# A change to a kernel

A Trainium2 kernel in Tile. Each change is traced through the code before it is run; then its result is given, and at the end why.

## The inputs

From the reference program:

~~~python
D_MODEL = 2048
BATCH = 1
SEQ = 512
DEPTH = 1
CHUNK = 64
D_MIX = D_MODEL
D_CONV = D_MIX // 2
CONV_GROUPS = 8
CONV_WIDTH = 3
D_GLA_V = D_MIX - D_CONV
GLA_HEADS = 4
GLA_DV = D_GLA_V // GLA_HEADS
GLA_DK = GLA_DV // 2
D_GLA_K = GLA_HEADS * GLA_DK
GATE_RANK = 16
GATE_NORMALIZER = 16.0
D_FF = 4 * D_MODEL
EPS = 1e-6
IN_SIZES = (D_CONV, D_CONV, D_CONV, D_GLA_K, D_GLA_K, D_GLA_V, D_GLA_V, GATE_RANK)
D_IN = sum(IN_SIZES)
kernel_name = "hymba_conv_gla_sqrelu_block"
_drawn_inputs = setup_inputs
def setup_inputs(seed: int = 0) -> dict:
    key = jax.random.key(seed)
    ks = jax.random.split(key, 14)
    f32 = jnp.float32
    nrm = lambda k, shape, s: jax.random.normal(k, shape, f32) * s
    gain = lambda k, shape: 1.0 + 0.02 * jax.random.normal(k, shape, f32)
    return {
        "x": jax.random.normal(ks[0], (BATCH, SEQ, D_MODEL), f32),
        "norm1_g": gain(ks[1], (DEPTH, D_MODEL)),
        "w_in": nrm(ks[2], (DEPTH, D_MODEL, D_IN), D_MODEL ** -0.5),
        "w_gate_up": nrm(ks[3], (DEPTH, GATE_RANK, D_GLA_K), GATE_RANK ** -0.5),
        "b_gate": nrm(ks[4], (DEPTH, D_GLA_K), 0.1),
        "conv_w": nrm(ks[5], (DEPTH, D_CONV, CONV_WIDTH), CONV_WIDTH ** -0.5),
        "conv_norm_g": gain(ks[6], (DEPTH, D_CONV)),
        "gla_norm_g": gain(ks[7], (DEPTH, GLA_DV)),
        "w_out": nrm(ks[8], (DEPTH, D_MIX, D_MODEL), D_MIX ** -0.5),
        "norm2_g": gain(ks[9], (DEPTH, D_MODEL)),
        "w_ff1": nrm(ks[10], (DEPTH, D_MODEL, D_FF), D_MODEL ** -0.5),
        "w_ff2": nrm(ks[11], (DEPTH, D_FF, D_MODEL), D_FF ** -0.5),
        "norm_f_g": gain(ks[12], (D_MODEL,)),
    }
def setup_inputs(seed=0):
    import zlib
    import numpy as np
    out = dict(_drawn_inputs(seed))
    spreads = {}
    factors = {'b_gate': 3.608,
     'conv_norm_g': 4.672,
     'gla_norm_g': 7.89,
     'norm2_g': 3.511,
     'norm_f_g': 2.913}
    for name, (base, spread) in spreads.items():
        noise = np.random.default_rng([zlib.crc32(name.encode()), seed]).standard_normal(out[name].shape)
        drawn = base * np.exp(spread * noise) if base else spread * noise
        out[name] = __import__('jax').numpy.asarray(drawn.astype(out[name].dtype))
    for name, factor in factors.items():
        out[name] = (out[name] * factor).astype(out[name].dtype)
    return out
~~~

## The kernel

This version passes the check below. Parts that the changes do not touch are left out, as marked.

~~~python
from contextlib import ExitStack, nullcontext
import concourse.bass as bass
import concourse.tile as tile
from concourse import mybir
from concourse.masks import make_identity
from concourse._compat import with_exitstack
F32 = mybir.dt.float32
F32R = mybir.dt.float32r
AF = mybir.ActivationFunctionType
ALU = mybir.AluOpType
PSUM = bass.MemoryType.PSUM
P = 128
SEQ = 512
D = 2048
NT = SEQ // P
KT = D // P
D_CONV = 1024
NG = 8
HEADS = 4
DK = 128
DV = 256
CHUNK = 64
NCHUNK = SEQ // CHUNK
RANK = 16
D_FF = 4 * D
EPS = 1e-6
UNIT = 1056
HALF = SEQ // 2
NPAIR = D_FF // (2 * P)
FORMS = (1, 5, 7, 3, 6, 2, 4)
RAWS = 4
ORDERS = ((1, 3, 2, 5, 7, 6, 4), (1, 6, 5, 3, 7, 2, 4))
NPRE = 2
Q0, K0, V0, O0, A0 = 3072, 3584, 4096, 5120, 6144
@with_exitstack
def hymba_kernel(
    ctx, tc, x, x_t, w_low, w_v, w_pairs, w_feat, w_gate, conv_w, conv_g, g1, g2, gla_g, gf,
    w_out, w_out_tail, w_ff1, w_ff2, w_ff2_short, w_ff2_last, out,
):
    nc = tc.nc
    V, S, T, G = nc.vector, nc.scalar, nc.tensor, nc.gpsimd
    const = ctx.enter_context(tc.tile_pool(name="const", bufs=1))
    act = ctx.enter_context(tc.tile_pool(name="act", bufs=1))
    wp = ctx.enter_context(tc.tile_pool(name="wp", bufs=2))
    front = ctx.enter_context(ExitStack())
    ps = front.enter_context(tc.tile_pool(name="ps", bufs=1, space=PSUM))
    def bank(name, tag="mm"):
        return ps.tile([P, 512], F32, name=name, tag=tag, bufs={"mm": 4, "aux": 2, "one": 2}[tag])
    def const_tile(name, shape, dt=F32):
        return const.tile(shape, dt, name=name, tag=name)
    last_cast = [None]
    def unit(src, n, name, pieces=1, before=None):
        raw = wp.tile([P, UNIT], F32, name=f"raw_{name}", tag="raw", bufs=RAWS)
        hi = wp.tile([P, UNIT], F32R, name=f"hi_{name}", tag="hi", bufs=3)
        lo = wp.tile([P, UNIT], F32R, name=f"lo_{name}", tag="lo", bufs=3)
        m = n // pieces
        for p in range(pieces):
# ... lines 58 to 64 left out
    def mm3(dst, l, r, start, stop):
        T.matmul(dst, l[0], r[0], start=start, stop=False)
        T.matmul(dst, l[0], r[1], start=False, stop=False)
        T.matmul(dst, l[1], r[0], start=False, stop=stop)
    def slot(name, i, shape):
        return act.tile(shape, F32R, name=name, tag=f"s{i}")
    pair_tiles = {}
    def parts(name, kt):
        if kt % 2 == 0 or (name, kt // 2) not in pair_tiles:
            pair_tiles[name, kt // 2] = [
                slot(f"{name}{p}_{kt // 2}", kt // 2 + 8 * n, [P, 2, SEQ]) for n, p in enumerate("hl")
            ]
        return [t[:, kt % 2, :] for t in pair_tiles[name, kt // 2]]
    def split_scaled(src, g, name, kt):
        hi, lo = parts(name, kt)
        S.activation(hi, src, AF.Copy, scale=g)
        V.scalar_tensor_tensor(out=lo, in0=src, scalar=g, in1=hi.bitcast(F32), op0=ALU.mult, op1=ALU.subtract)
        return hi, lo
    def split(src, name, kt, into=None):
        hi, lo = into or parts(name, kt)
        S.copy(hi, src)
        V.tensor_tensor(out=lo, in0=src, in1=hi.bitcast(F32), op=ALU.subtract)
        return hi, lo
    def rsqrt_of(dst, a, pool, name):
        t = pool.tile(list(a.shape), F32, name=f"t_{name}", tag=f"rs_t{a.shape[1]}", bufs=1)
        if a.shape[1] == SEQ:
            S.activation(dst, a, AF.Abs_reciprocal_sqrt)
            S.activation(t, dst, AF.Square)
            V.scalar_tensor_tensor(out=t, in0=t, scalar=-0.5, in1=a, op0=ALU.mult, op1=ALU.mult)
            V.scalar_tensor_tensor(out=dst, in0=t, scalar=1.5, in1=dst, op0=ALU.add, op1=ALU.mult)
            return
        S.activation(dst, a, AF.Sqrt)
        V.reciprocal(dst, dst)
        V.scalar_tensor_tensor(out=t, in0=dst, scalar=-0.5, in1=dst, op0=ALU.mult, op1=ALU.mult)
        V.tensor_tensor(out=t, in0=t, in1=a, op=ALU.mult)
        V.scalar_tensor_tensor(out=dst, in0=t, scalar=1.5, in1=dst, op0=ALU.add, op1=ALU.mult)
    def rsqrt_of_sum(dst, last, rest, n, pool, name):
        a, b, t = (pool.tile([P, 1], F32, name=f"{q}_{name}", tag=f"rl{q}") for q in "abt")
        V.tensor_reduce(out=a, in_=rest, op=ALU.add, axis=mybir.AxisListType.X)
        mean_eps(a, a, n)
        V.tensor_scalar_mul(b, a, -0.5)
        S.activation(dst, last, AF.Sqrt, bias=a, scale=1.0 / n)
        V.scalar_tensor_tensor(out=b, in0=last, scalar=-0.5 / n, in1=b, op0=ALU.mult, op1=ALU.add)
        V.reciprocal(dst, dst)
        V.scalar_tensor_tensor(out=t, in0=dst, scalar=b, in1=dst, op0=ALU.mult, op1=ALU.mult)
        V.scalar_tensor_tensor(out=dst, in0=t, scalar=1.5, in1=dst, op0=ALU.add, op1=ALU.mult)
    def sum_parts(dst, w, hl):
        T.matmul(dst, w, hl[0], start=True, stop=False)
        T.matmul(dst, w, hl[1], start=False, stop=True)
    def mean_eps(a, ss, n):
        V.tensor_scalar(out=a, in0=ss, scalar1=1.0 / n, scalar2=EPS, op0=ALU.mult, op1=ALU.add)
    g1t = const_tile("g1t", [P, KT])
    nc.scalar.dma_start(g1t, g1)
# ... lines 118 to 122 left out
    g2t = const_tile("g2t", [P, KT])
    cgt = const_tile("cgt", [P, NG])
    cwt = const_tile("cwt", [P, 3 * NG])
    for t, s in ((g2t, g2), (cgt, conv_g), (cwt, conv_w)):
        nc.gpsimd.dma_start(t, s)
    glag = const_tile("glag", [P, 2])
    nc.gpsimd.dma_start(glag, gla_g)
    S.mul(glag, glag, float(DK) ** -0.5)
    r1 = const_tile("r1", [P, NT])
# ... lines 132 to 138 left out
    G.affine_select(
        out=later, in_=later, pattern=[[-1, P]], compare_op=ALU.is_gt, fill=0.0,
        base=0, channel_multiplier=1,
    )
    V.memset(later[CHUNK:, :CHUNK], 0.0)
# ... lines 144 to 148 left out
    V.memset(block[CHUNK:, 1:2], 1.0 / 16.0)
    def feature_major(wsrc, src, name, hook=None):
        b = bank(f"fm_{name}")
        for kt in range(KT):
            if kt % 8 == 0:
                h, l = unit(wsrc[:, kt * P : (kt + 8) * P], 1024, f"{name}_{kt}")
            c = slice(kt % 8 * P, (kt % 8 + 1) * P)
            mm3(b, (h[:, c], l[:, c]), src[kt], kt == 0, kt == KT - 1)
            if hook:
                hook(kt)
        return b
    def token_major(src, wsrc, w0, nunit, ncol, ktu, name, put, hook=None, before=None, ready=(), ahead=None):
        bs = [bank(f"tm_{name}{i}") for i in range(NT)]
        last = nunit * ktu - 1
        for j in range(nunit):
# ... lines 164 to 167 left out
            for i in range(NT):
                t = slice(i * P, (i + 1) * P)
                for m in range(ktu):
                    kt = j * ktu + m
                    c = slice(m * ncol, (m + 1) * ncol)
                    mm3(bs[i][:, :ncol], (src[kt][0][:, t], src[kt][1][:, t]), (h[:, c], l[:, c]), kt == 0, kt == last)
            if hook:
                hook(j)
        if ahead:
            ahead()
# ... lines 178 to 180 left out
    def load_quarters(src, i0, n, name, order=(0, 1, 2, 3)):
        raws = [None] * 4
        for q in order:
            raw = wp.tile([P, UNIT], F32, name=f"raw_{name}{q}", tag="raw", bufs=RAWS)
            nc.sync.dma_start(raw[:, :n], src[i0 + q])
            raws[q] = raw[:, :n]
        return raws
    last_low = [None]
    def split_w(src, n, name, own=None, tag="own", bufs=1):
        if own is None:
            hi = wp.tile([P, UNIT], F32R, name=f"hi_{name}", tag="hi", bufs=3)
            lo = wp.tile([P, UNIT], F32R, name=f"lo_{name}", tag="lo", bufs=3)
        else:
            hi, lo = (
                own.tile([P, n], F32R, name=f"{e}_{name}", tag=tag if bufs > 1 else f"{tag}{e}", bufs=bufs)
                for e in ("hi", "lo")
            )
        S.copy(hi[:, :n], src)
        last_low[0] = V.tensor_tensor(out=lo[:, :n], in0=src, in1=hi[:, :n].bitcast(F32), op=ALU.subtract)
        return hi, lo
    def plus(in0, in1, n, name, into=None):
        w = into
        if w is None:
            w = sums[-1].tile([P, 1024], F32, name=f"w_{name}", tag="w", bufs=2)[:, :n]
        V.tensor_tensor(out=w, in0=in0, in1=in1, op=ALU.add)
        return w
    def block_forms(src, i0, n, name, order=(0, 1, 2, 3)):
        b12, b11, b21, b22 = load_quarters(src, i0, n, name, order)
        w = {}
        def parts_of(f, *own):
            if f in (5, 6) and 1 not in w:
                w[1] = plus(b11, b12, n, f"{name}5")
                w["early"] = f == 6
            if f == 6:
                w[3] = plus(w[1], b21, n, f"{name}6", None if w["early"] else w[1])
            if f == 4:
                w[4] = plus(w[3], b22, n, f"{name}4", w[3])
            if f == 7:
                w[7] = plus(b11, b21, n, f"{name}7")
            v = {1: b12, 3: b21, 2: b22, 5: w.get(1), 6: w.get(3), 4: w.get(4), 7: w.get(7)}[f]
            return split_w(v, n, f"{name}{f}", *own)
        return parts_of
    keep = front.enter_context(ExitStack())
    kp = keep.enter_context(tc.tile_pool(name="kp", bufs=1))
    kk = kp.tile([P, NT, 512], F32, name="kk", tag="kk")
    alow = kp.tile([P, NT, RANK], F32, name="alow", tag="alow")
    ss1 = kp.tile([P, NT, 2], F32, name="ss1", tag="ss1")
    a1 = kp.tile([P, NT], F32, name="a1", tag="a1")
    r1sq = kp.tile([P, NT], F32, name="r1sq", tag="r1sq")
    def along_free(dst, col, factor, name, pool):
        b = bank(f"{name}_ps", "one")
        d = None
        for i in range(NT + 1):
            if i:
                T.matmul(b[:, (i - 1) * P : i * P], onesg, d, start=True, stop=True)
            if i < NT:
                d = pool.tile([P, P], F32, name=f"{name}_d{i}", tag="diag", bufs=1)
                V.tensor_scalar_mul(d, ident, col[:, i : i + 1])
                yield
        S.activation(dst, b, AF.Copy, scale=factor)
    v_keep = [tc.dram_tile([P, NT, DV], F32, name=f"v_keep{h}") for h in range(HEADS)]
    og_keep = [tc.dram_tile([P, 2, SEQ], F32, name=f"og_keep{h}") for h in range(HEADS)]
    q_keep = [tc.dram_tile([P, 2, SEQ], F32, name=f"q_keep{h}") for h in range(HEADS // 2)]
    cb_keep = [tc.dram_tile([P, 2, SEQ], F32, name=f"cb_keep{h}") for h in range(NG // 2)]
    ch_keep = [[tc.dram_tile([P, 2, SEQ], F32, name=f"{n}_keep{h}") for h in range(NPRE // 2)] for n in ("cc", "ch")]
    u = []
    w_ready = []
    yt = [None] * KT
    banks_taken = [0]
    def next_bank(name):
        tag = ("mm", "mm", "mm", "mm", "aux", "aux", "one", "one")[banks_taken[0] % 8]
        banks_taken[0] += 1
        return bank(name, tag)
    with tc.tile_pool(name="mb", bufs=1) as mb:
        sums.append(mb)
        uforms = [{} for _ in range(KT // 2)]
        xp = [None] * (KT // 2)
        def x_pair(p):
            tag = ("b4", "b4", "w")[p % 3]
            xp[p] = mb.tile([P, 2, SEQ], F32, name=f"xt_{p}", tag=tag, bufs={"b4": 4, "w": 2}[tag])
            return xp[p]
        def load_u(p):
            part = x_pair(p)
            nc.sync.dma_start(part, x_t[:, 2 * p : 2 * p + 2, :])
            for m in range(2):
                S.activation(part[:, m, :], part[:, m, :], AF.Copy, scale=g1t[:, 2 * p + m : 2 * p + m + 1])
                u.append(parts("u", 2 * p + m))
            hi, lo = pair_tiles["u", p]
            S.copy(hi, part)
            V.tensor_tensor(out=lo, in0=part, in1=hi.bitcast(F32), op=ALU.subtract)
        def load_first(kt):
            part = (xp[kt // 2] if kt % 2 else x_pair(kt // 2))[:, kt % 2, :]
            nc.sync.dma_start(part, x_t[:, kt, :])
            u.append(split_scaled(part, g1t[:, kt : kt + 1], "u", kt))
        def u_forms(p):
            b = xp[p].rearrange("p a (b c) -> p (a b) c", b=2)
            t75, t63 = (
                mb.tile([P, 2, HALF], F32, name=f"uf{n}_{p}", tag=("q", "t", "x", "v")[p % 2 * 2 + n]) for n in range(2)
# ... lines 279 to 284 left out
            hi, lo = (mb.tile([P, 4, HALF], F32R, name=f"U{q}{p}", tag=f"U{q}{p}") for q in "hl")
# ... lines 286 to 325 left out
        def norm1():
            for i in range(NT):
                for c in range(2):
                    xi = mb.tile([P, D // 2], F32, name=f"x_{i}{c}", tag="b4", bufs=4)
                    nc.gpsimd.dma_start(xi, x[i * P : (i + 1) * P, c * (D // 2) : (c + 1) * (D // 2)])
                    S.activation(xi, xi, AF.Square, accum_out=ss1[:, i, c : c + 1])
                    yield
            V.tensor_reduce(out=a1, in_=ss1, op=ALU.add, axis=mybir.AxisListType.X)
            mean_eps(a1, a1, D)
            rsqrt_of(r1, a1, mb, "r1")
            V.tensor_tensor(out=r1sq, in0=r1, in1=r1, op=ALU.mult)
            yield from along_free(r1b, r1, float(P), "r1b", mb)
        steps1 = norm1()
        def project_v(n):
            dst = {}
            had = {}
            def value(f, name, in1, kind):
                t = mb.tile([P, 2, HALF], F32, name=f"{name}_{n}", tag=name)
                V.tensor_tensor(out=t, in0=dst[f].rearrange("p (a b) -> p a b", a=2), in1=in1, op=kind)
                had[name] = t
            def block(f, q, in1, kind):
                t = mb.tile([P, 2, HALF], F32, name=f"c{q}_{n}", tag="b4", bufs=4)
                V.tensor_tensor(out=t, in0=dst[f].rearrange("p (a b) -> p a b", a=2), in1=in1, op=kind)
                nc.gpsimd.dma_start(v_keep[2 * n + q % 2][:, q // 2 * 2 : q // 2 * 2 + 2, :], t)
            for grp in range(2):
                forms = block_forms(w_v, 4 * (2 * n + grp), 1024, f"v{n}{grp}", (0, 2, 3, 1) if grp == 0 else (0, 1, 2, 3))
                for f in ORDERS[grp]:
                    hi, lo = forms(f)
                    if f not in dst:
                        while len(dst) > 1 and later_copies:
                            later_copies.pop(0)()
# ... lines 357 to 371 left out
                    if f == 1:
                        had["q"] = mb.tile([P, 2, HALF], F32, name=f"q_{n}", tag="q")
# ... lines 374 to 389 left out
        for _ in steps1:
            pass
        def feature_pair(g, name):
            forms = block_forms(w_pairs, 4 * g, 1024, name)
            def product(f, dst, start):
                hi, lo = forms(f)
                for p in range(KT // 2):
                    c = slice(p * P, (p + 1) * P)
                    sh, sl = uforms[p][f]
                    for m, (l, r) in enumerate(((hi, sh), (hi, sl), (lo, sh))):
                        T.matmul(
                            dst[:, :HALF], l[:, c], r, start=start and p == m == 0,
                            stop=p == KT // 2 - 1 and m == 2, skip_group_check=True,
                        )
            def half(tag):
                return mb.tile([P, HALF], F32, name=f"{tag}_{name}", tag=tag)
            ba, bc, bd, bb, be = (next_bank(f"{k}_{name}") for k in "acdbe")
            y = mb.tile([P, 2, SEQ], F32, name=f"y_{name}", tag="b4", bufs=4)
            product(1, ba, True)
            q1 = half("q")
            S.copy(q1, ba[:, :HALF])
            product(5, bc, True)
            q5 = half("x")
            S.copy(q5, bc[:, :HALF])
            product(7, bd, True)
            product(3, bc, False)
            product(6, bb, True)
            u_ = half("t")
            V.tensor_tensor(out=u_, in0=bb[:, :HALF], in1=q1, op=ALU.subtract)
            v_ = half("v")
            V.tensor_tensor(out=v_, in0=bd[:, :HALF], in1=u_, op=ALU.add)
            V.tensor_tensor(out=y[:, 0, :HALF], in0=bc[:, :HALF], in1=u_, op=ALU.add)
            V.tensor_tensor(out=y[:, 0, HALF:], in0=q5, in1=v_, op=ALU.add)
            product(2, ba, False)
            product(4, be, True)
            S.copy(y[:, 1, :HALF], ba[:, :HALF])
            V.tensor_tensor(out=y[:, 1, HALF:], in0=be[:, :HALF], in1=v_, op=ALU.subtract)
            return y
        def times_r1(y):
            V.tensor_tensor(
                out=y, in0=y, in1=r1b.rearrange("p (a b) -> p a b", a=1).to_broadcast([P, 2, SEQ]), op=ALU.mult
            )
        for g in range(HEADS):
            y = feature_pair(g, f"og{g}")
            times_r1(y)
            S.activation(y, y, AF.Silu)
            nc.gpsimd.dma_start(og_keep[g], y)
        g0 = HEADS
        for n in range(2):
            for g in range(NPRE // 2):
                y = feature_pair(g0, f"c{'ch'[n]}{g}")
                times_r1(y)
                nc.gpsimd.dma_start(ch_keep[n][g], y)
                g0 += 1
        for keep_to in (*q_keep, *cb_keep):
            nc.gpsimd.dma_start(keep_to, feature_pair(g0, f"p{g0}"))
            g0 += 1
    with tc.tile_pool(name="mix", bufs=1, reuse_waits="tile") as mix:
        def wide(name, tag, bufs=1):
            return mix.tile([P, NT, 512], F32, name=name, tag=tag, bufs=bufs)
        r1sb = mix.tile([P, SEQ], F32, name="r1sb", tag="r1sb")
        eab = mix.tile([P, SEQ], F32, name="eab", tag="eab")
        temps = mix.tile([P, NT, 512], F32R, name="temps", tag="yr", bufs=2)
        graw = mix.tile([96, 512], F32, name="graw", tag="ha")
        g3 = temps[:96, 1, :]
        kd = [kk, wide("kk_odd", "kk2")]
        al3 = mix.tile([P, NT, 96], F32R, name="al3", tag="al3")
        alt = temps[:96, 2, :]
        dec_ps = bank("dec", "one")
        dec = mix.tile([P, HEADS * NCHUNK], F32, name="dec_s", tag="dec_s")
        def gate_alt():
            b = bank("altr", "aux")
            for i in range(NT):
                T.transpose(b[:96, i * P : (i + 1) * P], al3[:, i, :].bitcast(F32), ident)
            S.copy(alt, b[:96, :])
        mag = wide("mag", "og0")
        ls = wide("ls", "og1")
        def gate_in(i):
            b = bank(f"lg_{i}", "aux")
            T.matmul(b, alt[:, i * P : (i + 1) * P], g3, start=True, stop=True)
            S.activation(mag[:, i, :], b, AF.Abs)
            V.tensor_scalar_min(ls[:, i, :], b, 0.0)
        def gate_log():
            S.activation(mag, mag, AF.Exp, scale=-1.0)
            S.activation(mag, mag, AF.Ln, bias=1.0)
            V.tensor_tensor(out=ls, in0=ls, in1=mag, op=ALU.subtract)
        def gate_decay(i):
            hl = [mix.tile([P, 512], F32R, name=f"ls{p}_{i}", tag=f"{'hc'[i % 2]}{p}") for p in "hl"]
# ... lines 478 to 480 left out
            t = mix.tile([P, 512], F32, name=f"ge_{i}", tag="ha")
            S.activation(t, b, AF.Exp)
            for dst, c in ((kd[1], slice(CHUNK, P)), (kk, slice(0, CHUNK))):
                V.scalar_tensor_tensor(
                    out=dst[c, i, :], in0=kk[c, i, :], scalar=r1sq[c, i : i + 1], in1=t[c],
                    op0=ALU.mult, op1=ALU.mult,
                )
            G.memset(kk[CHUNK:, i, :], 0.0)
# ... lines 489 to 497 left out
        def load_head(h):
            queue = nc.gpsimd if h > 1 else nc.sync
            vv = mix.tile([P, NT, DV], F32, name=f"vv_{h}", tag="vv", bufs=3)
            queue.dma_start(vv, v_keep[h])
            qt = mix.tile([P, SEQ], F32, name=f"q_{h}", tag="q", bufs=3)
            queue.dma_start(qt, q_keep[h // 2][:, h % 2, :])
            vq[h] = vv, qt
        og = []
        def gate_setup():
            V.tensor_tensor(out=r1sb, in0=r1b, in1=r1b, op=ALU.mult)
            V.memset(graw, 0.0)
            for p in (0, 32, 64):
                nc.gpsimd.dma_start(graw[p : p + RANK + 1, :], w_gate)
            G.memset(kd[1][:CHUNK], 0.0)
            for i in range(NT):
# ... lines 513 to 521 left out
        def gates():
# ... lines 523 to 525 left out
            gate_alt()
            yield from along_free(eab, a1, float(P) * EPS, "eab", mix)
            V.tensor_copy(g3, graw)
            V.tensor_tensor(out=g3[32:64], in0=graw[32:64], in1=g3[32:64].bitcast(F32), op=ALU.subtract)
# ... lines 530 to 542 left out
            for h in range(HEADS):
                nc.gpsimd.dma_start(og[h // 2][:, h % 2 * 2 : h % 2 * 2 + 2, :], og_keep[h])
        def gla(h):
            states = []
# ... lines 547 to 550 left out
            def outputs(c):
                t = slice(c * CHUNK, (c + 1) * CHUNK)
                for d in range(2):
                    T.matmul(
                        o[d][:, t], states[c][:, d * P : (d + 1) * P], qt[:, t], start=True, stop=True,
                        skip_group_check=True,
                    )
            for c in range(NCHUNK):
# ... lines 559 to 564 left out
                st = mix.tile([P, DV], F32, name=f"st_{c}{h}", tag="st", bufs=4)
                if c == 0:
                    V.tensor_copy(st, kv[:, :DV])
                else:
                    V.scalar_tensor_tensor(
                        out=st, in0=states[-1], scalar=dec[:, h * NCHUNK + c : h * NCHUNK + c + 1],
                        in1=kv[:, :DV], op0=ALU.mult, op1=ALU.add,
                    )
                states.append(st)
# ... lines 574 to 577 left out
            sq = [mix.tile([P, SEQ], F32, name=f"osq_{h}{d}", tag=f"hs{d}") for d in range(2)]
# ... lines 579 to 581 left out
            hl = [mix.tile([P, SEQ], F32R, name=f"os{p}_{h}", tag=f"h{p}") for p in "hl"]
            split(sq[0], None, None, hl)
            yield from (None,) * 8
            m = bank(f"om_{h}", "one")
            sum_parts(m, onesr, hl)
            a = mix.tile([P, SEQ], F32, name=f"oa_{h}", tag="ha")
            V.scalar_tensor_tensor(out=a, in0=m, scalar=0.5 / DK, in1=eab, op0=ALU.mult, op1=ALU.add)
            rs = mix.tile([P, SEQ], F32, name=f"ors_{h}", tag="hs1")
            rsqrt_of(rs, a, mix, f"o{h}")
            for d in range(2):
                k = 2 * h + d
                g = og[k // 4][:, k % 4, :]
                t = mix.tile([P, SEQ], F32, name=f"oy_{k}", tag="hs0")
                V.scalar_tensor_tensor(
                    out=t, in0=o[d], scalar=glag[:, d : d + 1], in1=rs, op0=ALU.mult, op1=ALU.mult
                )
                V.tensor_tensor(out=g, in0=t, in1=g, op=ALU.mult)
            yield
        yraw = []
        cc_taken = [None]
        def conv(j, hook, hook_last, before_last):
            if j % 4 == 0:
                yraw.append(wide(f"y_{j}", "yr", bufs=2))
            def tiles():
                cb = mix.tile([P, SEQ], F32, name=f"cb_{j}", tag="cb", bufs=2)
                nc.gpsimd.dma_start(cb, cb_keep[j // 2][:, j % 2, :])
                return cb, mix.tile([P, SEQ], F32, name=f"cc_{j}", tag=f"hs{j}" if j < NPRE else "cc")
            def up_tile():
                if 0 < j < NPRE:
                    up = wide(f"up_{j}", "og0").rearrange("p a b -> p (a b)")[:, : SEQ + 2]
                else:
                    up = mix.tile([P, SEQ + 2], F32, name=f"up_{j}", tag="up")
                V.memset(up[:, 0:2], 0.0)
                return up
            if j < NPRE:
                (cb, cc), up = tiles(), up_tile()
                nc.gpsimd.dma_start(cc, ch_keep[0][j // 2][:, j % 2, :])
                nc.gpsimd.dma_start(up[:, 2:], ch_keep[1][j // 2][:, j % 2, :])
                yield from (None,) * (11 if j else 50)
                b = up[:, 2:]
            else:
                n = 2 * (j - NPRE)
                b = feature_major(w_feat[n], u, f"cc{j}", hook)
                cb, cc = tiles()
                cc_taken[0] = V.tensor_tensor(out=cc, in0=b, in1=r1sb, op=ALU.mult)
                before_last()
                b = feature_major(w_feat[n + 1], u, f"ch{j}", hook_last)
                up = up_tile()
            with tc.issue_after(cc_taken[0].ins) if j < NPRE else nullcontext():
                V.tensor_tensor(out=up[:, 2:], in0=b, in1=cc, op=ALU.mult)
            yield
            cv = mix.tile([P, SEQ], F32, name=f"cv_{j}", tag="cv")
            w = lambda k: cwt[:, 3 * j + k : 3 * j + k + 1]
            S.activation(cv, up[:, 0:SEQ], AF.Copy, scale=w(0))
            for k in (1, 2):
                V.scalar_tensor_tensor(
                    out=cv, in0=up[:, k : k + SEQ], scalar=w(k), in1=cv, op0=ALU.mult, op1=ALU.add
                )
                yield
            V.tensor_tensor(out=cv, in0=cb, in1=cv, op=ALU.mult)
            sq = mix.tile([P, SEQ], F32, name=f"csq_{j}", tag=f"hs{j}" if j < NPRE else "cc")
            S.activation(sq, cv, AF.Square)
            hl = [mix.tile([P, SEQ], F32R, name=f"cs{p}_{j}", tag=f"c{p}") for p in "hl"]
            yield
            split(sq, None, None, hl)
            yield from (None,) * 8
            m = bank(f"cm_{j}", "one")
            sum_parts(m, onesr, hl)
            a = mix.tile([P, SEQ], F32, name=f"ca_{j}", tag="ca")
            V.tensor_tensor(out=a, in0=m, in1=eab, op=ALU.add)
            rs = mix.tile([P, SEQ], F32, name=f"crs_{j}", tag="ha" if j < NPRE else "up")
            rsqrt_of(rs, a, mix, f"c{j}")
            V.scalar_tensor_tensor(
                out=yraw[j // 4][:, j % 4, :], in0=cv, scalar=cgt[:, j : j + 1], in1=rs,
                op0=ALU.mult, op1=ALU.mult,
            )
            yield
        def y_conv(j):
            yt[8 + j] = split(yraw[j // 4][:, j % 4, :], "y", 8 + j)
        def y_last(kt):
            if kt < 8:
                yt[kt] = split(og[kt // 4][:, kt % 4, :], "y", kt)
            elif kt < 15:
                y_conv(kt - 8)
            if kt in (5, 9):
                w_ready.append(unit(w_out[len(w_ready)], 1024, f"ready{kt}"))
        def first_convs():
            gens = [conv(j, None, None, None) for j in range(NPRE)]
            for n in range(90):
                next(gens[0], None)
                if n >= 55:
                    next(gens[1], None)
                yield
        ahead = first_convs()
        def all_steps():
            for _ in gates():
                next(ahead, None)
                yield
            yield from ahead
            for h in range(HEADS):
                yield from gla(h)
                yield from (None,) * 6
        steps = all_steps()
        rest = [iter(())]
        calls = [0]
        def hook(kt):
            calls[0] += 1
            next(steps, None)
            if calls[0] % 2:
                next(steps, None)
            next(ahead, None)
            next(rest[0], None)
        def flush():
            for g in (steps, rest[0]):
                for _ in g:
                    pass
        for j in range(NPRE, NG):
            last = j == NG - 1
            g = conv(j, hook, y_last if last else hook, flush if last else lambda: None)
            next(g)
            rest[0] = g
        for _ in rest[0]:
            pass
        y_conv(NG - 1)
    keep.close()
    a_keep = [tc.dram_tile([7, P, 4, HALF], F32, name=f"a_keep{q}") for q in range(8)]
    a_parts = {q: [tc.dram_tile([4, P, 4, HALF], F32R, name=f"a_{e}{q}") for e in "hl"] for q in range(0, 8, 2)}
    a_last = tc.dram_tile([2, P, 4, HALF], F32, name="a_last")
    c_keep = [[tc.dram_tile([P, 2, HALF], F32, name=f"c_keep{n}{q}") for q in range(4)] for n in range(4)]
    sums.append(ctx.enter_context(tc.tile_pool(name="wt", bufs=1, reuse_waits="tile")))
    hf = ctx.enter_context(tc.tile_pool(name="hf", bufs=1))
    late = ExitStack()
    res = late.enter_context(tc.tile_pool(name="res", bufs=1))
# ... lines 715 to 718 left out
    def load_xs(n):
        for i in range(NT):
            if n < 4:
                xs[n][i] = res.tile([P, 512], F32, name=f"xr_{n}{i}", tag=f"x{n % 2}{i}")
            else:
                xs[n][i] = xs[3][i][:, HALF:]
            if n < 3:
                nc.gpsimd.dma_start(xs[n][i], x[i * P : (i + 1) * P, chunks[n]])
            elif n == 3:
                nc.gpsimd.dma_start(xs[n][i], x[i * P : (i + 1) * P, 1536:2048])
    for n in range(2):
        load_xs(n)
# ... lines 731 to 734 left out
    PLACES = {7: 0, 5: 1, 1: 2, 6: 4, 2: 5, 4: 6, 3: 7}
    h_tiles, summed = {}, set()
    def h_load(p, pool):
        h = h_tiles[p] = pool.tile([P, 8, HALF], F32, name=f"h_{p}", tag="h", bufs=2)
        for e, k0 in ((0, 2), (1, 5)):
# ... lines 740 to 747 left out
            else:
                V.scalar_tensor_tensor(
                    out=to, in0=b, scalar=g2t[:, kt : kt + 1], in1=r1b, op0=ALU.mult, op1=ALU.mult
                )
    def h_sums(p, pool, between=None):
        if p not in h_tiles:
            h_load(p, pool)
        h = h_tiles[p]
        summed.add(p)
        V.tensor_tensor(
            out=h[:, 0:2, :], in0=h[:, 3:4, :].to_broadcast([P, 2, HALF]), in1=h[:, 2:7:4, :], op=ALU.subtract
        )
        if between:
            between()
        V.tensor_tensor(out=h[:, 4, :], in0=h[:, 2, :], in1=h[:, 1, :], op=ALU.subtract)
        V.tensor_tensor(out=h[:, 7, :], in0=h[:, 5, :], in1=h[:, 4, :], op=ALU.subtract)
    def h_pair(p, pool):
        if p not in summed:
            h_sums(p, pool, (lambda: h_parts(p, 0)) if p >= 4 else None)
        elif p >= 4:
            h_parts(p, 0)
        h = h_tiles[p]
        if p < 4:
            if p == 0:
                for n, f in enumerate(FORMS):
                    wide_forms[f] = [
                        hf.tile([P, 4, HALF], F32R, name=f"S{q}{f}", tag=f"h{2 * n + m}") for m, q in enumerate("hl")
# ... lines 775 to 781 left out
    def h_parts(p, e):
        h = h_tiles[p]
        a, b = ((0, 3), (4, 8))[e]
        hi, lo = (
            act.tile([P, 4, HALF], F32R, name=f"S{q}{p}{e}", tag=f"s{2 * (p - 4) + e + 8 * m}")
# ... lines 787 to 796 left out
    with tc.tile_pool(name="n2", bufs=1) as n2:
        ready = {}
        def first_weights():
            forms = block_forms(w_ff1, 0, 1024, "f1_0")
            for f in (1, 5):
                ready[f] = forms(f)
            ready["forms"] = forms
        def out_chunk(n, wsrc, w0, nunit, ncol, ktu, hook, ready=(), ahead=None):
            def put(i, b):
                xc = xs[n][i][:, :ncol]
                last_added[0] = V.tensor_tensor(out=xc, in0=b[:, :ncol], in1=xc, op=ALU.add)
                sq = bank(f"sq2_{n}{i}", "one")
                S.activation(sq[:, :ncol], xc, AF.Square, accum_out=ss2[:, i, n : n + 1])
                for c in range(chunks[n].start, chunks[n].stop, HALF):
                    keep_x = c_keep[c % 1024 // HALF][i // 2 * 2 + c // 1024]
                    nc.gpsimd.dma_start(keep_x[:, i % 2, :], xc[:, c - chunks[n].start :][:, :HALF])
            token_major(yt, wsrc, w0, nunit, ncol, ktu, f"op{n}", put, hook, None, ready, ahead)
        def steps_of(n, at):
            def hook(j):
                if j == 1 and n:
                    with tc.issue_after(last_cast[0].ins):
                        for i in range(NT):
                            xc = xs[n - 1][i][:, : chunks[n - 1].stop - chunks[n - 1].start]
                            S.activation(xc, xc, AF.Copy, scale=r1[:, i : i + 1])
                for what, p in at.get(j, ()):
                    what(p, n2)
            return hook
        for n in range(3):
            at = {2: ((h_pair, 2 * n - 2),), 5: ((h_pair, 2 * n - 1),)} if n else {}
# ... lines 826 to 828 left out
        for n in (3, 4):
# ... lines 830 to 834 left out
            out_chunk(n, w_out_tail, 4 * (n - 3), 4, HALF, 4, steps_of(n, at), (), first_weights if n == 4 else None)
        def multiply(f, dst, start, pairs=range(8)):
            hi, lo = ready[f]
            if 7 in pairs:
                del ready[f]
            for p in pairs:
                c = slice(p * P, (p + 1) * P)
                sh, sl = hforms[p][f]
                for m, (l, r) in enumerate(((hi, sh), (hi, sl), (lo, sh))):
                    T.matmul(
                        dst[:, :HALF], l[:, c], r, start=start and p == m == 0,
                        stop=p == 7 and m == 2, skip_group_check=True,
                    )
# ... lines 848 to 855 left out
    def fbank(name):
        return fb.tile([P, 512], F32, name=name, tag="fb", bufs=8)
    stage = ctx.enter_context(tc.tile_pool(name="stage", bufs=1, reuse_waits="tile"))
    PLACE = {1: 0, 2: 1, 4: 2, 7: 3, 5: 4, 6: 5, 3: 6}
    first = [(hf, f"h{n}") for n in range(14)]
    second = [(act, f"s{k + 8 * m}") for e in range(2) for k in range(e, 8, 2) for m in range(2)]
    def in_slot(slot, name, dt=F32R):
        return slot[0].tile([P, 4, HALF], dt, name=name, tag=slot[1])
    aforms = {}
    raw_forms = {}
    def form_load(blk, grp, k):
        f = ORDERS[grp][k]
        if grp == 0 and PLACE[f] > 2:
            aforms[blk, 0, f] = [in_slot(first[2 * k + e], f"a{'hl'[e]}{blk}0{f}") for e in range(2)]
            for dst, src in zip(aforms[blk, 0, f], a_parts[2 * blk]):
                nc.gpsimd.dma_start(dst, src[PLACE[f] - 3])
            return
        m = 2 if (blk, grp) == (3, 1) else 4
        name = f"st_{blk}{grp}{f}"
        raw = stage.tile([P, 4, HALF], F32, name=name, tag="st", bufs=4)
        nc.gpsimd.dma_start(raw[:, :m, :], a_keep[2 * blk + grp][PLACE[f]][:, :m, :])
        raw_forms[blk, grp, k] = raw
    def form_split(blk, grp, k):
        f = ORDERS[grp][k]
        raw = raw_forms[blk, grp, k]
# ... lines 881 to 888 left out
        V.tensor_tensor(out=lo[:, :m, :], in0=raw[:, :m, :], in1=hi[:, :m, :].bitcast(F32), op=ALU.subtract)
        aforms[blk, grp, f] = hi, lo
    AGENDA_FIRST = (
# ... lines 892 to 894 left out
    AGENDA = (
# ... lines 896 to 904 left out
        for p, _, what, g, k in sorted(todo, key=lambda t: t[:2]):
            agenda.setdefault((8 * blk - 2 + p // 7, p % 7), []).append((what, blk, g, k))
    def on_agenda(*key):
        for what, *args in agenda.get(key, ()):
            what(*args)
    with tc.tile_pool(name="f1", bufs=1, reuse_waits="tile") as f1:
        sixth = [None]
        def second_norm():
            a2 = f1.tile([P, NT], F32, name="a2", tag="a2")
            V.tensor_reduce(out=a2, in_=ss2, op=ALU.add, axis=mybir.AxisListType.X)
            mean_eps(a2, a2, D)
            rsqrt_of(r2, a2, f1, "r2")
            V.reciprocal(a2, r1)
            V.tensor_tensor(out=r2, in0=r2, in1=a2, op=ALU.mult)
            V.tensor_tensor(out=r2, in0=r2, in1=r2, op=ALU.mult)
        for g in range(NPAIR):
            if g == 1:
                front.close()
                fb = ctx.enter_context(tc.tile_pool(name="fb", bufs=1, space=PSUM, reuse_waits="tile"))
            forms = block_forms(w_ff1, 4 * g, 1024, f"f1_{g}") if g else ready["forms"]
            def product(f, dst, start, pairs=range(8)):
                if f not in ready:
                    with tc.issue_after(sixth[0].ins) if g == 1 else nullcontext():
                        ready[f] = forms(f, *((stage, "st", 4) if (g, f) == (0, 6) else ()))
                    if (g, f) == (0, 6):
                        sixth[0] = last_low[0]
                        with tc.issue_after(sixth[0].ins):
                            second_norm()
                multiply(f, dst, start, pairs)
                if 7 in pairs:
                    on_agenda(g - NPAIR, FORMS.index(f))
            def half(name, bufs=2):
                return f1.tile([P, HALF], F32, name=f"{name}_{g}", tag=name, bufs=bufs)
# ... lines 938 to 942 left out
            y = f1.tile([P, 8, HALF], F32, name=f"y_{g}", tag="y", bufs=2)
# ... lines 944 to 965 left out
            if g >= NPAIR - 2:
                nc.gpsimd.dma_start(a_last[g - NPAIR + 2], y[:, 0:4, :])
                continue
            V.tensor_tensor(
# ... lines 970 to 972 left out
            V.tensor_tensor(out=y[:, 7, :], in0=y[:, 2, :], in1=y[:, 6, :], op=ALU.subtract)
            if g // 4 not in a_parts:
                nc.gpsimd.dma_start(
                    a_keep[g // 4][:, :, g % 4, :].rearrange("f p c -> p f c"), y[:, 1:8, :]
                )
                continue
            hi = stage.tile([P, 4, HALF], F32R, name=f"yh_{g}", tag="st", bufs=4)
            S.copy(hi, y[:, 4:8, :])
            lo = y[:, 4:8, :].bitcast(F32R)
            V.tensor_tensor(out=lo, in0=y[:, 4:8, :], in1=hi.bitcast(F32), op=ALU.subtract)
            nc.gpsimd.dma_start(a_keep[g // 4][:3, :, g % 4, :].rearrange("f p c -> p f c"), y[:, 1:4, :])
            for dst, src in zip(a_parts[g // 4], (hi, lo)):
                nc.gpsimd.dma_start(dst[:, :, g % 4, :].rearrange("f p c -> p f c"), src)
    with tc.tile_pool(name="ff", bufs=1, reuse_waits="tile") as ff:
        def product2(blk, grp, f, m, dst, hi, lo):
            ah, al = aforms[blk, grp, f]
            for k in range(m):
                c = slice(k * HALF, (k + 1) * HALF)
                for i in range(2):
                    t = slice(i * P, (i + 1) * P)
                    d = dst[:, i * HALF : (i + 1) * HALF]
                    for e, (l, r) in enumerate(((ah, hi), (ah, lo), (al, hi))):
                        T.matmul(
                            d, l[:, k, t], r[:, c], start=grp == k == i == e == 0,
                            stop=grp == 1 and k == m - 1 and e == 2, skip_group_check=True,
                        )
        def evict(blk, n, f, dst, had):
            p = dst[f].rearrange("p (a b) -> p a b", a=2)
            def value(name, in0, in1, kind, bufs):
                t = ff.tile([P, 2, HALF], F32, name=f"{name}_{blk}{n}", tag=name[0], bufs=bufs)
                V.tensor_tensor(out=t, in0=in0, in1=in1, op=kind)
                return t
            def block(q, in0, in1, kind):
                t = value(f"c{q}", in0, in1, kind, 4)
                for i in range(2):
                    k = q // 2 * 2 + i
                    S.activation(t[:, i, :], t[:, i, :], AF.Copy, scale=r2[:, k : k + 1])
                nc.gpsimd.dma_start(c_keep[n][q], t, accum_op=ALU.add)
            if f == 1:
                had["q"] = ff.tile([P, 2, HALF], F32, name=f"q_{blk}{n}", tag="q", bufs=1)
# ... lines 1013 to 1027 left out
        def load_x(n):
            for i in range(NT):
                for c in range(2):
                    nc.gpsimd.dma_start(x3t[i][c][:, n, :], c_keep[n][i // 2 * 2 + c][:, i % 2, :])
        order = (0, 2, 1, 3)
        units_of = [(n, j) for n in order for j in range(2)]
        early = {}
        def ask_early():
            for g in range(2):
                early["a", g] = ff.tile([P, 4, HALF], F32, name=f"raw_a{g}", tag=f"early{g}")
                nc.sync.dma_start(early["a", g], a_last[g])
            for n, j in units_of[:4]:
                early[n, j] = stage.tile([P, 4, HALF], F32, name=f"raw_e{n}{j}", tag="st", bufs=4)
                nc.sync.dma_start(early[n, j].rearrange("p a b -> p (a b)"), w_ff2_last[2 * n + j])
        due = []
        def evict_one():
            evict(*due.pop(0))
        for blk in range(4):
            for n in range(4):
# ... lines 1047 to 1049 left out
                for grp in range(2):
# ... lines 1051 to 1057 left out
                    for f in ORDERS[1 if carried else grp]:
                        with tc.issue_after(last_low[0].ins) if blk == n == grp == 0 else nullcontext():
                            hi, lo = forms(f)
                        if f not in dst:
                            dst[f] = fbank(f"f2_{blk}{n}{f}")
                        product2(blk, grp, f, m, dst[f], hi, lo)
                        if grp == 1:
                            due.append((blk, n, f, dst, had))
                        if due and (grp == 0 or len(due) > waiting):
                            evict_one()
                        on_agenda(8 * blk + 2 * n + grp, ORDERS[grp].index(f))
                    while due and grp == 1 and (blk < 3 or n == 3):
                        evict_one()
# ... lines 1071 to 1079 left out
        slots = first + second[:7]
        taken = [0]
        def next_slot(name):
            taken[0] += 1
            return in_slot(slots[taken[0] - 1], name)
        def pair_split(src, name):
            hi, lo = next_slot(f"{name}h"), next_slot(f"{name}l")
            last_cast[0] = S.copy(hi, src)
            V.tensor_tensor(out=lo, in0=src, in1=hi.bitcast(F32), op=ALU.subtract)
            return hi, lo
        w2 = {}
        def last_weights(n, j):
            if (n, j) in early:
                raw = early[n, j]
            else:
                raw = wp.tile([P, UNIT], F32, name=f"raw_e{n}{j}", tag="raw", bufs=RAWS)[:, :1024]
                nc.sync.dma_start(raw, w_ff2_last[2 * n + j])
                raw = raw.rearrange("p (a b) -> p a b", a=4)
            hi, lo = pair_split(raw, f"w{n}{j}")
            for e in range(2):
                w2[n, 2 * j + e] = [t[:, 2 * e : 2 * e + 2, :].rearrange("p a b -> p (a b)") for t in (hi, lo)]
# ... lines 1101 to 1108 left out
        gft = [stage.tile([P, 4, HALF], F32, name=f"gft{c}", tag="st", bufs=4) for c in range(2)]
        for c in range(2):
            nc.gpsimd.dma_start(
                gft[c], gf[:, c * 1024 : (c + 1) * 1024].to_broadcast([P, 1024]).rearrange("p (a b) -> p a b", a=4)
            )
        ss3 = ff.tile([P, NT, 5], F32, name="ss3", tag="ss3")
        V.memset(ss3, 0.0)
        def flat(t, n):
            return t[n // 2][:, 2 * (n % 2) : 2 * (n % 2) + 2, :].rearrange("p a b -> p (a b)")
        for i in range(NT):
# ... lines 1119 to 1121 left out
            for n in order:
                b = fbank(f"e_{i}{n}")
                halves = [slice(0, HALF), slice(HALF, 512)] if (i, n) == (NT - 1, 3) else [slice(0, 512)]
                for h, c in enumerate(halves):
# ... lines 1126 to 1128 left out
                    V.scalar_tensor_tensor(
                        out=x3[n][:, c], in0=b[:, c], scalar=r2[:, i : i + 1], in1=x3[n][:, c], op0=ALU.mult, op1=ALU.add
                    )
                    sq = ff.tile([P, 2, HALF], F32, name=f"sq3_{n}{i}{h}", tag="c", bufs=4)
# ... lines 1133 to 1137 left out
                    if n < 3:
                        V.tensor_tensor(out=x3[n], in0=x3[n], in1=flat(gft, n), op=ALU.mult)
                    else:
                        if h == 0:
                            x3g = ff.tile([P, 2, HALF], F32, name=f"x3g_{i}", tag="x", bufs=1)
                            x3g = x3g.rearrange("p a b -> p (a b)")
                        V.tensor_tensor(out=x3g[:, c], in0=x3[n][:, c], in1=flat(gft, n)[:, c], op=ALU.mult)
            a3 = ff.tile([P, 1], F32, name=f"a3_{i}", tag="a3", bufs=2)
            r3 = ff.tile([P, 1], F32, name=f"r3_{i}", tag="r3", bufs=2)
            if i == NT - 1:
                rsqrt_of_sum(r3, ss3[:, i, 4:5], ss3[:, i, 0:4], D, ff, f"f{i}")
            else:
                V.tensor_reduce(out=a3, in_=ss3[:, i, :], op=ALU.add, axis=mybir.AxisListType.X)
                mean_eps(a3, a3, D)
                rsqrt_of(r3, a3, ff, f"f{i}")
            cs = [slice(n * 512, (n + 1) * 512) for n in range(4)]
            for n in range(2):
                S.activation(x3[n], x3[n], AF.Copy, scale=r3)
            V.tensor_scalar_mul(x3[2], x3[2], r3)
            V.tensor_scalar_mul(x3[3], x3g, r3)
            for n in (2, 0, 3, 1):
                queue = nc.scalar if i == NT - 1 and n == 1 else nc.sync
                queue.dma_start(out[t, cs[n]], x3[n])
def laid_out(inputs):
    import numpy as np
    get = lambda n: np.ascontiguousarray(inputs[n])
    def units(w, ktu, ncol):
        k, n = w.shape
        w = w.reshape(k // (P * ktu), ktu, P, n // ncol, ncol).transpose(3, 0, 2, 1, 4)
        return np.ascontiguousarray(w).reshape(-1, P, ktu * ncol)
    w = get("w_in")[0]
    t0 = np.concatenate([w[:, A0:], w[:, K0:V0]], axis=1)
    feat = []
    for j in range(NPRE, NG):
        for base in (D_CONV, 2 * D_CONV):
            feat.append(w[:, base + j * P : base + (j + 1) * P])
    pairs = [w[:, O0:A0], *(w[:, c : c + NPRE * P] for c in (D_CONV, 2 * D_CONV)), w[:, Q0:K0], w[:, : NG * P]]
    wo = np.concatenate([get("w_out")[0][1024:], get("w_out")[0][:1024]])
    ff2 = get("w_ff2")[0]
    def quarters(w, m):
        w = w.reshape(m, 2, P, 2, 4, HALF).transpose(4, 1, 3, 2, 0, 5).reshape(4, 4, P, m * HALF)
        return w[:, [1, 0, 2, 3]]
    f2 = np.stack([quarters(ff2[1024 * q : 1024 * (q + 1)], 4) for q in range(7)])
    f2_full = np.concatenate([f2[:6].reshape(3, 2, 4, 4, P, 1024).transpose(0, 2, 1, 3, 4, 5).reshape(-1, P, 1024),
                              f2[6].reshape(-1, P, 1024)])
    def feature_pairs(w):
        n = w.shape[1] // (2 * P)
        w = w.reshape(8, 2, P, n, 2, P).transpose(3, 1, 4, 2, 0, 5).reshape(n, 4, P, 8 * P)
        return np.ascontiguousarray(w[:, [1, 0, 2, 3]]).reshape(4 * n, P, 8 * P)
    wv = w[:, V0:O0].reshape(2, 4, 2, P, 2, 2, HALF).transpose(4, 0, 2, 5, 3, 1, 6).reshape(4, 4, P, 4 * HALF)
    return {
        "x": get("x")[0],
        "x_t": get("x")[0].T.reshape(KT, P, SEQ).transpose(1, 0, 2),
        "w_low": units(t0, 4, 264),
        "w_v": np.ascontiguousarray(wv[:, [1, 0, 2, 3]]).reshape(-1, P, 4 * HALF),
        "w_pairs": feature_pairs(np.concatenate(pairs, axis=1)),
        "w_feat": units(np.concatenate(feat, axis=1), 16, 128),
        "w_gate": np.concatenate([get("w_gate_up")[0], get("b_gate")], axis=0),
        "conv_w": get("conv_w")[0].reshape(NG, P, 3).transpose(1, 0, 2).reshape(P, 3 * NG),
        "conv_g": get("conv_norm_g")[0].reshape(NG, P).T,
        "g1": get("norm1_g")[0].reshape(KT, P).T,
        "g2": get("norm2_g")[0].reshape(KT, P).T,
# ... lines 1200 to 1208 left out
def build(nc, shapes):
    args = [nc.dram_tensor(f"in_{n}", s, F32, kind="ExternalInput").ap() for n, s in shapes.items()]
    args.append(nc.dram_tensor("out_0", (SEQ, D), F32, kind="ExternalOutput").ap())
    with tile.TileContext(nc) as tc:
        hymba_kernel(tc, *args)
def kernel(**inputs):
    import numpy as np
    import concourse.bacc as bacc
    from concourse.bass_utils import run_bass_kernel_spmd
    arrays = {n: np.ascontiguousarray(a) for n, a in laid_out(inputs).items()}
    nc = bacc.Bacc("TRN2", target_bir_lowering=False, num_devices=1, dynamic_dma_scratch_size=8192)
    build(nc, {n: a.shape for n, a in arrays.items()})
    r = run_bass_kernel_spmd(nc, [{f"in_{n}": a for n, a in arrays.items()}], core_ids=[0])
    return r.results[0]["out_0"][None]
~~~

## The check

Each version is built for the chip and then run in the instruction-level simulator with its race detector on. The run must end, and the outputs must be finite and agree with the reference within bounds. A version can fail by a data race, a semaphore race, a deadlock, NaN or inf, wrong values, a read of memory that it has not written, or a refusal by the build. The simulator fills memory that was never written with NaN and refuses most reads of bytes that still belong to an earlier tile. Tile gives a tile its slot at its first write; tiles of one tag take their slots in the order in which the code first writes them, while other ready work may be reordered; a deadlock over slots is found when the kernel is built.

## Change 1, to the kernel above

~~~diff
--- before.py
+++ after.py
@@ -31,6 +31,7 @@
 RAWS = 4
 ORDERS = ((1, 3, 2, 5, 7, 6, 4), (1, 6, 5, 3, 7, 2, 4))
 NPRE = 2
+SECOND = (4, 5)
 Q0, K0, V0, O0, A0 = 3072, 3584, 4096, 5120, 6144
 @with_exitstack
 def hymba_kernel(
@@ -242,6 +243,7 @@
     og_keep = [tc.dram_tile([P, 2, SEQ], F32, name=f"og_keep{h}") for h in range(HEADS)]
     q_keep = [tc.dram_tile([P, 2, SEQ], F32, name=f"q_keep{h}") for h in range(HEADS // 2)]
     cb_keep = [tc.dram_tile([P, 2, SEQ], F32, name=f"cb_keep{h}") for h in range(NG // 2)]
+    cc_second = tc.dram_tile([P, 2, SEQ], F32, name="cc_second")
     ch_keep = [[tc.dram_tile([P, 2, SEQ], F32, name=f"{n}_keep{h}") for h in range(NPRE // 2)] for n in ("cc", "ch")]
     u = []
     w_ready = []
@@ -441,6 +443,11 @@
                 times_r1(y)
                 nc.gpsimd.dma_start(ch_keep[n][g], y)
                 g0 += 1
+        y = feature_pair(g0, "cc2")
+        for _ in range(2):
+            times_r1(y)
+        nc.gpsimd.dma_start(cc_second, y)
+        g0 += 1
         for keep_to in (*q_keep, *cb_keep):
             nc.gpsimd.dma_start(keep_to, feature_pair(g0, f"p{g0}"))
             g0 += 1
@@ -602,10 +609,12 @@
         def conv(j, hook, hook_last, before_last):
             if j % 4 == 0:
                 yraw.append(wide(f"y_{j}", "yr", bufs=2))
-            def tiles():
+            def tiles(cc=None):
                 cb = mix.tile([P, SEQ], F32, name=f"cb_{j}", tag="cb", bufs=2)
                 nc.gpsimd.dma_start(cb, cb_keep[j // 2][:, j % 2, :])
-                return cb, mix.tile([P, SEQ], F32, name=f"cc_{j}", tag=f"hs{j}" if j < NPRE else "cc")
+                if cc is None:
+                    cc = mix.tile([P, SEQ], F32, name=f"cc_{j}", tag=f"hs{j}" if j < NPRE else "cc")
+                return cb, cc
             def up_tile():
                 if 0 < j < NPRE:
                     up = wide(f"up_{j}", "og0").rearrange("p a b -> p (a b)")[:, : SEQ + 2]
@@ -620,12 +629,17 @@
                 yield from (None,) * (11 if j else 50)
                 b = up[:, 2:]
             else:
-                n = 2 * (j - NPRE)
-                b = feature_major(w_feat[n], u, f"cc{j}", hook)
-                cb, cc = tiles()
-                cc_taken[0] = V.tensor_tensor(out=cc, in0=b, in1=r1sb, op=ALU.mult)
+                n = 2 * (j - NPRE) - sum(i < j for i in SECOND)
+                if j not in SECOND:
+                    b = feature_major(w_feat[n], u, f"cc{j}", hook)
+                    cb, cc = tiles()
+                    cc_taken[0] = V.tensor_tensor(out=cc, in0=b, in1=r1sb, op=ALU.mult)
+                    n += 1
+                else:
+                    cb, cc = tiles(yraw[1][:, SECOND.index(j) + 2, :])
+                    nc.gpsimd.dma_start(cc, cc_second[:, SECOND.index(j), :])
                 before_last()
-                b = feature_major(w_feat[n + 1], u, f"ch{j}", hook_last)
+                b = feature_major(w_feat[n], u, f"ch{j}", hook_last)
                 up = up_tile()
             with tc.issue_after(cc_taken[0].ins) if j < NPRE else nullcontext():
                 V.tensor_tensor(out=up[:, 2:], in0=b, in1=cc, op=ALU.mult)
@@ -687,7 +701,7 @@
         def hook(kt):
             calls[0] += 1
             next(steps, None)
-            if calls[0] % 2:
+            if calls[0] % 3:
                 next(steps, None)
             next(ahead, None)
             next(rest[0], None)
@@ -1169,9 +1183,10 @@
     t0 = np.concatenate([w[:, A0:], w[:, K0:V0]], axis=1)
     feat = []
     for j in range(NPRE, NG):
-        for base in (D_CONV, 2 * D_CONV):
+        for base in (D_CONV, 2 * D_CONV)[j in SECOND :]:
             feat.append(w[:, base + j * P : base + (j + 1) * P])
-    pairs = [w[:, O0:A0], *(w[:, c : c + NPRE * P] for c in (D_CONV, 2 * D_CONV)), w[:, Q0:K0], w[:, : NG * P]]
+    pairs = [w[:, O0:A0], *(w[:, c : c + NPRE * P] for c in (D_CONV, 2 * D_CONV)),
+             w[:, D_CONV + SECOND[0] * P : D_CONV + (SECOND[1] + 1) * P], w[:, Q0:K0], w[:, : NG * P]]
     wo = np.concatenate([get("w_out")[0][1024:], get("w_out")[0][:1024]])
     ff2 = get("w_ff2")[0]
     def quarters(w, m):
~~~

### Trace

1. The hunks, in order.
- `SECOND = (4, 5)` is a new global.
- `cc_second` is a DRAM tile `[P, 2, SEQ]`.
- After the `ch_keep` loop, one more `feature_pair(g0, "cc2")` runs, `times_r1` is applied twice, a gpsimd DMA stores it, and `g0 += 1`.
- `tiles(cc=None)` may take a given buffer for cc.
- In `conv`, n is renumbered. For j = 4, 5 the cc product is replaced by a DMA from `cc_second` into `yraw[1][:, 2 or 3, :]` (tag `yr`). The ch product reads `w_feat[n]`.
- `hook` takes its extra step on `calls % 3` instead of `calls % 2`.
- `laid_out` drops two blocks from `feat` and adds 256 columns to `pairs`.

2. Weight order in `w_pairs`, 256 columns per group. `O0:A0` is 1024 columns, groups 0..3. The two NPRE slices are groups 4 and 5. The new slice is D_CONV+512 to D_CONV+768, group 6. q is groups 7, 8 and cb groups 9..12. The kernel consumes og 0..3, then 4 and 5, then "cc2" at g0 = 6, then `q_keep` at 7, 8 and `cb_keep` at 9..12. These agree. Feature tile 0 of the pair is block 4 and tile 1 is block 5, matching `SECOND.index(j)`.

3. Weight order in `w_feat`. `(D_CONV, 2 * D_CONV)[j in SECOND :]` slices from 1 when true, so only the ch block remains. The list is cc2, ch2, cc3, ch3, ch4, ch5, cc6, ch6, cc7, ch7. In `conv`: j=2 gives n=0 then 1; j=3 gives 2, 3; j=4 gives 4-0=4; j=5 gives 6-1=5; j=6 gives 8-2=6, 7; j=7 gives 10-2=8, 9. All ten match, and the last index is 9.

4. Scaling. Before, cc was b times `r1sb`, which `gate_setup` sets to r1b·r1b. Now y is multiplied by `r1b` twice in place on Vector. `r1b` was finished by `for _ in steps1: pass` before the feature pairs. The ch factor stays unscaled and `up` is their product, so r1² appears once, as before. The in-place operations have equal input and output patterns and both operands in SBUF, which is legal. y is a `b4` tile, and `feature_pair` writes all four of its quarters first.

5. Does the DMA read `cc_second` before it is stored? It is a `dram_tile`, written whole by the gpsimd DMA and read later in the code. The Trainium skill says two DMAs on one queue are not ordered by the queue, so the order must come from a completion wait. The tile's tracked read-after-write gives one, as for `ch_keep`.

6. The borrowed buffer. Does `yraw[1]` exist at j = 4? The first line of `conv(4)` appends `y_4`, and `conv(0)` appended `y_0` at the first `next(ahead)`. So index 1 is `y_4`. Tag `yr` has two slots: `temps` and `y_0` hold them, and `y_4` must take a freed slot. Its first write is now the cc DMA, after 64 hook calls (j=2 and j=3, 32 each). Before, it was the end of conv 4, near call 64+32+12 = 108.

7. Is `y_0` first written before that? `conv(0)` yields 50 times, then once after up, twice for the taps, once after sq and 8 times, so its write falls on advance 63. `hook` advances `ahead` at least once per call, so 64 calls suffice even without the gates' own advances. The order temps, y_0, y_4 holds.

8. Are the accesses of `temps` traced by then? 64 calls give 64 + 43 = 107 steps of `gates`/gla. Printed users are `alt` and `g3`, read in `gate_in`. The yields of `gates` are partly left out, so the exact step is not visible. But `mag`, written by `gate_in`, shares `og0` with `up_1`, which is taken at advance 56 of `ahead`. With about 2.67 advances per call that is call 21, and the intended order puts `gate_in` before it. That leaves some 43 calls of margin before `y_4`, though the left-out lines prevent a full proof.

9. Does the cc data collide with results? j=4 uses slice 2 and j=5 slice 3. Results go to slices 0 and 1 for conv 4 and 5. Conv 6 overwrites slice 2 in its last step, after up_4 read it; conv 7 does the same with slice 3. `y_conv(6)` and `y_conv(7)` read after those writes. A tracked write-after-read covers each, and each slice is filled before its read.

10. Conv 3's rest now has only the 16 hooks of ch4, not 32. Counting from after its first yield: calls 1, 2 taps, 3 sq, 4 to 11 split and empty yields, 12 the bank, `crs_3` and the `yraw` write, 13 the end. All fit in 16. So `crs_3` (tag `up`) precedes `up_4`, and `csq_3` (tag `cc`) precedes `csq_4`. Conv 4's rest fits in ch5, and conv 5's fits in cc6, before `cc_6` is written. `cb_4` needs the slot of `cb_2`, last read in conv 2's third step, during cc3. No slot cycle appears.

11. `cc_taken[0]` must be set before the first `issue_after`, which is reached on advance 51. It is set after 16 calls of cc2. In 16 calls `hook` makes 16 + 11 = 27 steps, hence at most 27 + 16 = 43 advances. 43 < 51, so `.ins` is never asked of None. For j ≥ NPRE a `nullcontext` is used, so skipping the assignment at 4 and 5 harms nothing.

12. Phase of `hook`. Advances per gates step were 2.5/1.5 = 1.67 and are now 2.67/1.67 = 1.6. `gates` therefore runs slightly further relative to `ahead`. That helps `mag` before `up_1`. Could the `og` tiles, loaded at the end of `gates`, now be written before `up_1`, which is taken at advance 56? That would need `gates` to reach its og loads by about step 34. Those lines are left out, so this remains an open but narrow risk.

13. Total steps. Hook calls were 5·32 + 16 = 176, giving 264 steps; now 32+32+16+16+32+16 = 144, giving 240. Any remainder is drained by `flush` before ch7, so `y_last` still reads finished `og`. `uforms` and `mb` are still live at the extra pair, whose seven forms follow the same bank and tag sequence, so no SBUF is added.

14. Weighing. Indices, scaling, slices and the counted slot orders all close. The riskiest new access is the early DMA into `yraw[1][:, 2, :]`, closed by the 64 calls before it, with `y_0` written at advance 63 and tracked release of `temps`. What remains is a possible slot deadlock from the hidden yields of `gates`, on `og0` or `yr`. The forecast is a pass.

Verdict before the run: it passes the check (chance of passing: 78 in 100).

### Result

The version passed the check. It also gave the right result on a Trainium2 chip.

## Why change 1 passed

A near version deadlocked:

~~~text
DeadlockException: Deadlock detected!
Tile yh_4_5982 (needed by I-5984, InstTensorCopy from kernel.py::86) is waiting for a slot of tag 's4' of pool 'act' (bufs=1); all of that tag's slots are held by uh_4_428.
Tile yh_5_6000 (needed by I-6002, InstTensorCopy from kernel.py::86) is waiting for a slot of tag 's5' of pool 'act' (bufs=1); all of that tag's slots are held by uh_5_436.
Tile csq_3_5266 (needed by I-5267, InstActivation from kernel.py::655) is waiting for a slot of tag 'cc' of pool 'mix' (bufs=1); all of that tag's slots are held by cc_4_5243.
[cut]
~~~

From that version to this one:

~~~diff
--- before.py
+++ after.py
@@ -610,8 +610,10 @@
             if j % 4 == 0:
                 yraw.append(wide(f"y_{j}", "yr", bufs=2))
-            def tiles():
+            def tiles(cc=None):
                 cb = mix.tile([P, SEQ], F32, name=f"cb_{j}", tag="cb", bufs=2)
                 nc.gpsimd.dma_start(cb, cb_keep[j // 2][:, j % 2, :])
-                return cb, mix.tile([P, SEQ], F32, name=f"cc_{j}", tag=f"hs{j}" if j < NPRE else "cc")
+                if cc is None:
+                    cc = mix.tile([P, SEQ], F32, name=f"cc_{j}", tag=f"hs{j}" if j < NPRE else "cc")
+                return cb, cc
             def up_tile():
                 if 0 < j < NPRE:
@@ -635,5 +637,5 @@
                     n += 1
                 else:
-                    cb, cc = tiles()
+                    cb, cc = tiles(yraw[1][:, SECOND.index(j) + 2, :])
                     nc.gpsimd.dma_start(cc, cc_second[:, SECOND.index(j), :])
                 before_last()
~~~

The easiest place to break was the one-slot tag `cc`. In a projected conv, `cc_{j}` is first written after `feature_major(w_feat[n], u, f"cc{j}", hook)`. For j = 3, 6 and 7 its 16 hooks carry the previous conv past `csq_{j-1}`, which has the same tag.

For j = 4 and 5 that call is gone. The load is traced at once, before the hooks of ch4 resume conv 3.

The near version used plain `tiles()`, so `cc_4` took the slot first. The message names the pair: csq_3 waits for 'cc', held by cc_4. The code likely closes the cycle. `cc_4` is released by the product into `up_4`. `up_4` is first written after `crs_3` in one-slot tag `up`, and `crs_3` depends on `csq_3`. The waits on 's4' and 's5' are likely downstream, because blocked projections still need the u tiles.

`tiles(yraw[1][:, SECOND.index(j) + 2, :])` takes both loads out of `cc`. Conv 3's rest reaches `csq_3` on its third hook and `crs_3` on its twelfth, within ch4's 16 hooks. Slices 2 and 3 stay unused until convs 6 and 7 write results, after both products have read them. `y_4` follows `y_0` in `yr`: 64 hook calls precede it, and `y_0` needs 63 advances.

The rule is the stated first-write order of tiles in one tag; the message shows where that order blocked.

The trace in hindsight. The forecast was right. Steps 6, 7, 9 and 10 decided it: the borrowed slices, the order in `yr`, and 13 resumptions of conv 3 inside 16 hooks. Step 10 has `csq_3` before `csq_4`, but never says that a `cc_4` left in `cc` would come before `csq_3` and deadlock.

Step 13 is false in "follow the same bank and tag sequence". Each pair takes five entries of the eight-entry cycle in `next_bank`, so the extra pair starts five entries after the previous one and shifts all later pairs.

Steps 8 and 12 rested on the left-out yields of `gates`. The pass settles their doubt about a slot cycle on `og0` or `yr` in this build.

To carry over. When a projection that ran hooks is replaced by a load, check whether the load's tile now gets its first write before the previous generator's tiles of the same one-slot tag. Then follow what must run to release it.
